# A change to a kernel

A Trainium2 kernel in raw Bass. Each change is traced through the code before it is run; then its result is given, and at the end why.

## The inputs

From the reference program:

~~~python
D_MODEL = 1024
BATCH = 1
SEQ = 1024
DEPTH = 2
DEC_BATCH = 8
DEC_SEQ = 8
PAST_LEN = 256
PAGE_SIZE = 128
N_A_LAYERS = DEPTH // 2
N_B_LAYERS = DEPTH - N_A_LAYERS
D_FF = 4 * D_MODEL
EPS = 1e-6
A_HEADS = 8
A_DK = D_MODEL // A_HEADS
A_DV = D_MODEL // A_HEADS
A_QK_W = A_HEADS * A_DK
A_V_W = A_HEADS * A_DV
A_CONV = 4
A_CHUNK = 64
A_CONV_W = 2 * A_QK_W + A_V_W
A_IN_W = A_CONV_W + A_V_W + 2 * A_HEADS
B_HEADS = 8
B_HD = D_MODEL // (2 * B_HEADS)
B_QK_W = B_HEADS * 2 * B_HD
B_V_W = B_HEADS * 2 * B_HD
ROPE_THETA = 500000.0
ROT_DIM = B_HD // 4
Q_BLOCK = 128
kernel_name = "yoco_gdn_diffattn_step"
~~~

The reference program's inputs, by name, type and shape:

~~~text
x_prompt: float32 [1, 1024, 1024]
x_sample: float32 [8, 8, 1024]
cache_k: float32 [20, 128, 8, 2, 64]
cache_v: float32 [20, 128, 8, 128]
page_table: int32 [8, 2]
state_delta: float32 [1, 8, 8, 128, 128]
state_conv: float32 [1, 8, 3, 3072]
ln_mix: float32 [2, 1024]
ln_mlp: float32 [2, 1024]
w_up: float32 [2, 1024, 4096]
w_down: float32 [2, 4096, 1024]
w_in_a: float32 [1, 1024, 4112]
conv_a: float32 [1, 4, 3072]
a_log: float32 [1, 8]
dt_bias: float32 [1, 8]
o_norm_a: float32 [1, 128]
w_out_a: float32 [1, 1024, 1024]
ln_kv: float32 [1024]
w_kv: float32 [1024, 2048]
k_norm: float32 [64]
w_q_b: float32 [1, 1024, 1024]
q_norm_b: float32 [1, 64]
lam_q1: float32 [1, 64]
lam_k1: float32 [1, 64]
lam_q2: float32 [1, 64]
lam_k2: float32 [1, 64]
subln_b: float32 [1, 128]
w_out_b: float32 [1, 1024, 1024]
~~~

## The kernel

This version passes the check below. Parts that the changes do not touch are left out, as marked.

~~~python
import math
import numpy as np
import concourse.bass as bass
from concourse import mybir
F32 = mybir.dt.float32
F32R = mybir.dt.float32r
BF16 = mybir.dt.bfloat16
I32 = mybir.dt.int32
ALU = mybir.AluOpType
ACT = mybir.ActivationFunctionType
AX = mybir.AxisListType
ds = bass.ds
P = 128
D = 1024
# ... lines 15 to 17 left out
NS = NB * NQ
# ... lines 19 to 25 left out
EPS = 1e-6
TAPS = 4
CONVW = 3 * D
U = SEQ // P + 1
UW = U * P
NG = 3
GW = 3 * P
LV = 7
HB = P // 2
B_HD = 64
# ... lines 36 to 40 left out
LAM_INIT = 0.8 - 0.6 * math.exp(-0.3)
NEG = -1e30
# ... lines 43 to 65 left out
class Steps:
    def __init__(self, nc, name, per=1):
        self.sem, self.per = nc.alloc_semaphore(name), per
    def at(self, i, k=None):
        v = i * self.per + (self.per if k is None else k)
        return max(v, 0) if isinstance(v, int) else v
# ... lines 72 to 80 left out
def program(nc, x_prompt, x_sample, cache_k, cache_v, page_table, state_delta, state_conv,
# ... lines 82 to 87 left out
    class Region:
        def __init__(self, at):
            self.at = at
        def tensor(self, name, shape, dt=F32):
            size = int(np.prod(shape[1:])) * (2 if dt == BF16 else 4)
            t = nc.alloc_sbuf_tensor_at(name, shape, dt, offset=base + self.at)
            self.at += (size + 31) // 32 * 32
            assert self.at <= top, (name, self.at, top)
            return t
    mem = Region(0)
    XH = mem.tensor("x_hi", [P, KC, TP], F32R)
    XL = mem.tensor("x_lo", [P, KC, TP], F32R)
# ... lines 100 to 105 left out
    IDENT = mem.tensor("ident", [P, P])
# ... lines 107 to 115 left out
    PS = nc.alloc_psum_tensor("ps", [P, 8, 512], F32)
# ... lines 117 to 127 left out
    def scale_slab(pool, s, g):
# ... lines 129 to 132 left out
        nc.gpsimd.tensor_tensor(RAW[s.slot][:, :, :], RAW[s.slot][:, :, :],
                                gain(g).unsqueeze(2).to_broadcast([P, KC, P]), ALU.mult).then_inc(w_scaled.sem, 1)
    def hi_slab(act, s):
        act.wait_ge(w_scaled.sem, w_scaled.at(s.n))
        act.wait_ge(w_used.sem, w_used.at(s.n - 2))
        nc.scalar.activation(WH[s.slot][:, :, :], RAW[s.slot][:, :, :], ACT.Copy).then_inc(w_hi.sem, 1)
# ... lines 139 to 142 left out
    def slab_products(s, bank, xh, xl, ks, chunks, cols=None, first=True, last=True):
# ... lines 144 to 173 left out
    HSA = keep.tensor("head_scalars_all", [P, H, 6, U])
    HS = keep.tensor("head_scalars", [P, 6, U])
    E8A = keep.tensor("sample_decay_all", [P, H, NB])
    E8 = keep.tensor("sample_decay", [P, NB])
    CWH = keep.tensor("conv_w_head", [P, TAPS, 3])
# ... lines 179 to 230 left out
    def start_tensor(pe):
# ... lines 232 to 245 left out
        nc.tensor.transpose(PS[:, 3, 0:44], PROWS[:, :], IDENT[0:44, 0:44]).then_inc(s_tr.sem, 1)
        pe.wait_ge(s_cp.sem, s_cp.at(0))
        nc.tensor.transpose(PS[:, 3, 0:96], CROWS[:, :], IDENT[0:96, 0:96]).then_inc(s_tr.sem, 1)
# ... lines 249 to 263 left out
    def start_scalar(act):
        exp_ln_set()
        for t in range(U):
# ... lines 267 to 275 left out
            for half in range(2):
                ins = nc.scalar.activation(XH[:, 4 * half:4 * half + 4, t * P:t * P + w],
                                           PS[:, b + half, :].rearrange("p (k c) -> p k c", k=4)[:, :, 0:w], ACT.Copy)
            ins.then_inc(t_hi.sem, 1)
        act.wait_ge(s_tr.sem, s_tr.at(0))
        nc.scalar.activation(PAR[:, :], PS[:, 3, 0:44], ACT.Copy).then_inc(s_cp.sem, 1)
        act.wait_ge(s_tr.sem, s_tr.at(1))
        nc.scalar.activation(CW[:, :, :, :].rearrange("p a b c -> p (a b c)"), PS[:, 3, 0:96], ACT.Copy).then_inc(s_cp.sem, 1)
        act.wait_ge(l_dv.sem, l_dv.at(1))
        nc.scalar.activation(LSC[:, 2:4], LSC[:, 0:2], ACT.Exp).then_inc(l_ac.sem, 1)
        act.wait_ge(l_pe.sem, l_pe.at(0))
        nc.scalar.activation(LAM[:, :], PS[:, 3, 0:2], ACT.Copy).then_inc(s_cp.sem, 1)
        act.wait_ge(s_tr.sem, s_tr.at(2))
        nc.scalar.activation(SCT[:, :, :, :, :].rearrange("p s h b w -> p (s h b w)").rearrange("p (k c) -> p k c", k=2),
                             PS[:, 4:6, 0:288], ACT.Copy).then_inc(s_cp.sem, 1)
    def start_vector(dve):
# ... lines 292 to 298 left out
        for t in range(U):
# ... lines 300 to 306 left out
            for half in range(2):
                c = (slice(None), slice(4 * half, 4 * half + 4), slice(t * P, t * P + w))
                ins = nc.vector.tensor_tensor(XL[c], PS[:, b + half, :].rearrange("p (k c) -> p k c", k=4)[:, :, 0:w],
                                              XH[c].bitcast(F32), ALU.subtract)
            ins.then_inc(t_lo.sem, 1)
# ... lines 312 to 323 left out
    QKV = [mem.tensor(f"{n}_t", [P, UW]) for n in "qkv"]
    ZS = mem.tensor("z_silu", [P, TP])
    QD = mem.tensor("q_decayed", [P, UW])
    a_lt = mem.at
    LT = mem.tensor("lower_t", [P, U, HB])
    LX = mem.tensor("lower_cross_t", [HB, U, HB])
    a_at = mem.at
    AT = mem.tensor("level_t", [P, 3, U, HB])
    a_t = mem.at
    TU = mem.tensor("inverse_pair", [P, 2, U, HB])
    a_u = mem.at
    UI = mem.tensor("inverse_t", [P, U, P])
    a_y = mem.at
    YY = mem.tensor("half_product", [P, U, HB])
    mem.at = a_y + UW * 4
    ATT = mem.tensor("attn_t", [P, U, P])
    a_k = mem.at
    KB = mem.tensor("k_scaled", [P, U, P])
    KD = mem.tensor("k_decayed", [P, U, P])
    VB = mem.tensor("v_scaled", [P, U, P])
    UU = [mem.tensor(f"u{i}", [P, P]) for i in range(2)]
    ST = [mem.tensor(f"state{i}", [P, P]) for i in range(2)]
    U8T = mem.tensor("u_sample_t", [P, P])
    OR = MIX[:, H - 1, :]
    U8 = mem.tensor("u_sample", [NS, P])
# ... lines 349 to 358 stand in the diff
    WBR = mem.tensor("w_ba_raw", [P, KC, P])
    WBH = mem.tensor("w_ba_hi", [P, KC, P], F32R)
    WBL = mem.tensor("w_ba_lo", [P, KC, P], F32R)
    BAF = mem.tensor("ba_features", [P, TP])
    BA = mem.tensor("ba", [P, U, 16])
    GT = [mem.tensor(f"gate{i}", [P, H, U]) for i in range(4)]
# ... lines 365 to 371 left out
    g_act = Steps(nc, "gate_scalar")
# ... lines 373 to 386 left out
    def gates_gpsimd(pool):
        pool.wait_ge(s_cp.sem, s_cp.at(0))
        pool.wait_ge(gp, 80)
        nc.gpsimd.tensor_tensor(WBR[:, :, :], WBR[:, :, :],
                                gain(G_MIX0).unsqueeze(2).to_broadcast([P, KC, P]), ALU.mult).then_inc(g_pool.sem, 1)
    def gates_tensor(pe):
# ... lines 393 to 409 left out
        for u in range(U):
            nc.tensor.matmul(PS[:, 5, u * H:(u + 1) * H], INC[:, 0 if u < U - 1 else 3, :], HSA[:, :, 0, u],
                             start=True, stop=True)
        for u in range(U):
            nc.tensor.matmul(PS[:, 6, u * H:(u + 1) * H], ONES[:, :] if u < U - 1 else BO8[:, :], HSA[:, :, 0, u],
# ... lines 415 to 418 left out
    def gates_scalar(act):
        act.wait_ge(g_pool.sem, g_pool.at(0))
        nc.scalar.activation(WBH[:, :, :], WBR[:, :, :], ACT.Copy).then_inc(g_act.sem, 1)
        act.wait_ge(t_bc.sem, t_bc.at(U - 1))
        nc.scalar.activation(RSTD[:, 0:SEQ].rearrange("p (a c) -> p a c", a=2), PS[:, 0:2, :], ACT.Ln,
                             scale=1.0 / D, bias=EPS).then_inc(n_ln.sem, 1)
        nc.scalar.activation(RSTD[:, SEQ:T], PS[:, 2, 0:NS], ACT.Ln, scale=1.0 / D, bias=EPS).then_inc(n_ln.sem, 1)
        act.wait_ge(n_ln.sem, n_ln.at(1))
        nc.scalar.activation(RSTD[:, 0:T], RSTD[:, 0:T], ACT.Exp, scale=-0.5).then_inc(n_rs.sem, 1)
        act.wait_ge(g_dve.sem, g_dve.at(4))
        nc.scalar.activation(GT[0][:, :, :], GT[0][:, :, :], ACT.Exp, scale=-1.0).then_inc(g_act.sem, 1)
        nc.scalar.activation(GT[2][:, :, :], GT[1][:, :, :], ACT.Abs).then_inc(g_act.sem, 1)
        act.wait_ge(g_act.sem, g_act.at(2))
        nc.scalar.activation(GT[2][:, :, :], GT[2][:, :, :], ACT.Exp, scale=-1.0).then_inc(g_act.sem, 1)
        act.wait_ge(g_act.sem, g_act.at(3))
# ... lines 434 to 440 stand in the diff
        nc.scalar.activation(E8A[:, :, :], PS[:, 7, 0:H * NB].rearrange("p (h b) -> p h b", b=NB),
                             ACT.Exp).then_inc(g_act.sem, 1)
    def gates_vector(dve):
        n = [0]
        def step(ins):
            ins.then_inc(g_dve.sem, 1)
            n[0] += 1
            dve.wait_ge(g_dve.sem, g_dve.at(n[0] - 1))
        dve.wait_ge(s_cp.sem, s_cp.at(3))
        dve.wait_ge(g_act.sem, g_act.at(0))
        step(nc.vector.tensor_tensor(WBL[:, :, :], WBR[:, :, :], WBH[:, :, :].bitcast(F32), ALU.subtract))
        step(nc.vector.memset(BA[:, :, :], 0.0))
# ... lines 453 to 461 left out
        step(nc.vector.tensor_copy(BA[0:NS, U - 1, :], PS[0:NS, 2, 3 * P - 2 * H:3 * P]))
        step(nc.vector.tensor_copy(GT[0][:, :, :], BA[:, :, 0:H].rearrange("p u h -> p h u")))
        step(nc.vector.tensor_tensor(GT[1][:, :, :], BA[:, :, H:2 * H].rearrange("p u h -> p h u"),
                                     ADT[:, 1, :].unsqueeze(2).to_broadcast([P, H, U]), ALU.add))
        dve.wait_ge(g_act.sem, g_act.at(5))
        step(nc.vector.tensor_scalar(GT[0][:, :, :], GT[0][:, :, :], 1.0, None, ALU.add))
        step(nc.vector.reciprocal(HSA[:, :, 1, :], GT[0][:, :, :]))
        step(nc.vector.scalar_tensor_tensor(GT[2][:, :, :], GT[1][:, :, :], 0.0, GT[2][:, :, :], ALU.max, ALU.add))
        step(nc.vector.tensor_tensor(GT[2][:, :, :], GT[2][:, :, :],
                                     ADT[:, 0, :].unsqueeze(2).to_broadcast([P, H, U]), ALU.mult))
        step(nc.vector.tensor_scalar(HSA[:, :, 0, :], GT[2][:, :, :], -1.0, None, ALU.mult))
        nc.vector.memset(HSA[NS:P, :, 0, U - 1:U], 0.0)
        step(nc.vector.memset(HSA[NS:P, :, 1, U - 1:U], 0.0))
        step(nc.vector.tensor_tensor(GZ[:, :, :], HSA[:, :, 0, U - 1:U].to_broadcast([P, H, NB]),
                                     BMF[:, :].unsqueeze(1).to_broadcast([P, H, NB]), ALU.mult))
        dve.wait_ge(g_pe.sem, g_pe.at(2))
# ... lines 478 to 485 stand in the diff
            nc.vector.memset(QKV[i][:, T:UW], 0.0)
        step(nc.vector.memset(QD[:, T:UW], 0.0))
        assert n[0] == 16, n[0]
    a_ev = Steps(nc, "conv_in_ready", 4)
    a_cw = Steps(nc, "conv_w_ready")
# ... lines 491 to 498 left out
    q_mu = Steps(nc, "qk_normed")
    o_sq = Steps(nc, "o_squared")
    o_pe = Steps(nc, "o_sums", 3)
    o_ln = Steps(nc, "o_rstd", 4)
    o_mu = Steps(nc, "o_gated", 2)
# ... lines 504 to 516 stand in the diff
    d_t0 = Steps(nc, "inverse_start", 3)
    NR = 3 * (LV - 1)
    d_py = Steps(nc, "half_product_ready", NR)
    d_yc = Steps(nc, "half_product_copied", NR)
    d_pz = Steps(nc, "join_ready", NR)
    d_tu = Steps(nc, "inverse_updated", NR)
# ... lines 523 to 527 left out
    d_uc = Steps(nc, "u_copied", U + 1)
    d_po = Steps(nc, "o_ready", U)
    d_oc = Steps(nc, "o_copied", U)
    d_ps = Steps(nc, "state_products", U)
# ... lines 532 to 535 left out
    def cols(u, n=1):
        return slice(u * P, (u + n) * P)
    def g3(t, G, n=3):
        return t[:, 3 * G:3 * G + n, :]
    def w3(t, G):
        return t[:, G * GW:(G + 1) * GW].rearrange("p (u c) -> p u c", u=3)
    def b3(bank, n=3):
        return PS[:, bank, 0:n * P].rearrange("p (u c) -> p u c", u=n)
# ... lines 544 to 547 left out
    def hcols(x, n=1):
        return slice(x * HB, (x + n) * HB)
    def gc(t, G, n=3):
        return t[:, 3 * G:3 * G + n, :].rearrange("p u c -> p (u c)")
    TI, UC = TU[:, 0], TU[:, 1]
# ... lines 553 to 577 left out
    def pe_norm(pe, steps, sq, ln, i, c):
        if c == 0:
            pe.wait_ge(sq.sem, sq.at(i))
        else:
            if c == 2:
                pe.wait_ge(ln.sem, ln.at(i, c - 1))
# ... lines 584 to 594 stand in the diff
                u = 3 * G + x
# ... lines 596 to 619 stand in the diff
            for x in range(3):
                for v in range(2):
                    r = half_rows(v)
                    mm = nc.tensor.matmul(PS[r, 7 - G % 2, hcols(x)], AT[r, 0, 3 * G + x, :], EYE[r, :],
                                          start=True, stop=True)
            mm.then_inc(d_pa.sem, 1)
    def delta_levels_tensor(pe, h):
        def half(r):
            L, G = r // 3 + 1, r % 3
            if L < LV - 1:
                pe.wait_ge(d_at.sem, d_at.at(h, 3 * L + G + 1))
# ... lines 631 to 636 stand in the diff
            pe.sem_inc(d_go, 1)
            for x in range(level_units(L, G)):
                u = 3 * G + x
                if L == LV - 1:
                    mm = nc.tensor.matmul(PS[HB:P, G, hcols(x)], LX[:, u, :], TI[0:HB, u, :], start=True, stop=True)
                    continue
                for v in range(2):
                    q = half_rows(v)
                    mm = nc.tensor.matmul(PS[q, G, hcols(x)], AT[q, L % 3, u, :], TI[q, u, :], start=True, stop=True)
            mm.then_inc(d_py.sem, 1)
        def join(r):
# ... lines 648 to 651 left out
            else:
                pe.wait_ge(d_sc.sem, d_sc.at(h))
# ... lines 654 to 656 left out
            for x in range(level_units(L, G)):
                u = 3 * G + x
                if L == LV - 1:
                    mm = nc.tensor.matmul(PS[0:HB, 3 + r % 2, hcols(x)], YY[HB:P, u, :], UC[HB:P, u, :],
# ... lines 661 to 674 left out
        for G in range(NG):
# ... lines 676 to 682 left out
    def scan_u(pe, h, t):
# ... lines 684 to 686 left out
        else:
            pe.wait_ge(d_uc.sem, d_uc.at(h, t))
# ... lines 689 to 693 left out
    def scan_o(pe, h, t):
        if t == 0:
            pe.wait_ge(d_am.sem, d_am.at(h))
        pe.wait_ge(d_uc.sem, d_uc.at(h, t + 1))
# ... lines 698 to 701 left out
        nc.tensor.matmul(PS[:, 4, 0:P], UU[t % 2][:, :], ATT[:, t, :], start=(t == 0), stop=True).then_inc(d_po.sem, 1)
        nc.tensor.matmul(PS[:, 5, 0:P], KD[:, t, :], UU[t % 2][:, :], start=True, stop=True).then_inc(d_ps.sem, 1)
    def scan_sample_u(pe, h):
        pe.wait_ge(d_uc.sem, d_uc.at(h, U - 1))
        pe.wait_ge(d_si, 16 * h + 16)
        last = U - 1
# ... lines 708 to 711 left out
        mm = nc.tensor.matmul(PS[:, 3, 0:NS], VB[:, last, :], UI[:, last, 0:NS], start=False, stop=True,
                              skip_group_check=True)
        mm.then_inc(d_pu.sem, 1)
    def scan_sample_o(pe, h):
        last = U - 1
        pe.wait_ge(d_uc.sem, d_uc.at(h, U))
        pe.wait_ge(d_oc.sem, d_oc.at(h, U - 1))
        nc.tensor.transpose(PS[:, 4, 0:P], U8T[:, :], IDENT[:, :]).then_inc(d_pu.sem, 1)
# ... lines 720 to 723 left out
        pe.wait_ge(d_uc.sem, d_uc.at(h))
        mm = nc.tensor.matmul(PS[:, 3, 0:NS], U8[:, :], ATT[0:NS, last, 0:NS], start=False, stop=True,
                              skip_group_check=True)
        mm.then_inc(d_po.sem, 1)
    def scan_sample_state(pe, h):
        last = U - 1
# ... lines 730 to 734 left out
        mm.then_inc(d_ps.sem, 1)
# ... lines 736 to 780 left out
    def tail_tensor(pe, h, g):
# ... lines 782 to 786 left out
        for s in range(3):
            mm = nc.tensor.transpose(PS[0:27, 7, cols(s)], TAIL[:, s, :], IDENT[:, :])
        mm.then_inc(a_tp.sem, 1)
    def act_norm(act, sq, pe_s, ln, i, src, scale):
        nc.scalar.activation(SQ[:, :], src, ACT.Square).then_inc(sq.sem, 1)
        for c in range(3):
            act.wait_ge(pe_s.sem, pe_s.at(i, c + 1))
            nc.scalar.activation(RN[:, c * GRP:(c + 1) * GRP], PS[:, 6 + c % 2, 0:GRP], ACT.Ln,
                                 scale=scale, bias=EPS).then_inc(ln.sem, 1)
        act.wait_ge(ln.sem, ln.at(i, 3))
        nc.scalar.activation(RN[:, :], RN[:, :], ACT.Exp, scale=-0.5).then_inc(ln.sem, 1)
    def silu(act, g, s, more=False):
        if s < 3:
            act.wait_ge(a_cv.sem, a_cv.at(3 * g + s))
            nc.scalar.activation(QKV[s][:, 0:T], QKV[s][:, 0:T], ACT.Silu).then_inc(a_si.sem, 1)
        else:
            act.wait_ge(a_ev.sem, a_ev.at(4 * g + 3))
            nc.scalar.activation(ZS[:, :], ZS[:, :], ACT.Silu).then_inc(a_si.sem, 1)
        if not more:
            exp_ln_set()
# ... lines 807 to 816 stand in the diff
            if r == 10:
                hi_slab(act, slab)
            act.wait_ge(d_py.sem, d_py.at(h, r + 1))
            if L == 1:
                act.wait_ge(d_kk.sem, d_kk.at(h))
            else:
                act.wait_ge(d_pz.sem, d_pz.at(h, r - 2))
            rows = slice(0, P) if L < LV - 1 else half_rows(1)
            nc.scalar.activation(gc(YY, G, n)[rows], PS[rows, G, 0:n * HB], ACT.Copy).then_inc(d_yc.sem, 1)
            if L == LV - 1:
                for v in range(2):
                    q = half_rows(v)
                    ins = nc.scalar.activation(g3(UI, G)[q, :, hcols(v)], UC[q, 3 * G:3 * G + 3, :], ACT.Copy)
                ins.then_inc(d_dc.sem, 1)
        for G in range(NG):
            act.wait_ge(d_pw.sem, d_pw.at(h, G + 1))
            act.wait_ge(d_py.sem, d_py.at(h))
            nc.scalar.activation(g3(WT, G), b3(G), ACT.Copy, scale=-1.0).then_inc(d_wc.sem, 1)
    def u_scalar(act, h, t):
        act.wait_ge(d_pu.sem, d_pu.at(h, t + 1))
        if t < U - 1:
            if t >= 2:
# ... lines 839 to 849 stand in the diff
            act.wait_ge(o_mu.sem, o_mu.at(h, 0))
        w = tile_width(t)
        nc.scalar.activation(OR[:, t * P:t * P + w],
                             PS[:, 4 if t < U - 1 else 3, 0:w], ACT.Copy).then_inc(d_oc.sem, 1)
    def delta_window_scalar(act, h, g):
        for s in range(4):
# ... lines 856 to 863 left out
            if g is not None and s == 2:
                act.wait_ge(a_si.sem, a_si.at(4 * g + 0))
                if h is not None:
                    act.wait_ge(d_at.sem, d_at.at(h))
                    act.wait_ge(d_py.sem, d_py.at(h))
                    act.wait_ge(q_mu.sem, q_mu.at(2 * h + 1))
                    act.wait_ge(d_pw.sem, d_pw.at(h))
                act_norm(act, q_sq, q_pe, q_ln, 2 * g, QKV[0][:, 0:TP], 1.0)
                silu(act, g, 1)
            if s == 3:
                if h is not None:
                    act.wait_ge(d_oc.sem, d_oc.at(h))
                    if g is not None:
                        act.wait_ge(q_mu.sem, q_mu.at(2 * g))
# ... lines 878 to 881 left out
                if g is not None:
                    act.wait_ge(a_tp.sem, a_tp.at(g))
                    act.wait_ge(a_to, 32 * g)
                    nc.scalar.activation(TAILT[:, :, :].rearrange("p s c -> p (s c)"), PS[0:27, 7, 0:GW],
                                         ACT.Copy).then_inc(a_tc.sem, 1)
                    act.wait_ge(a_si.sem, a_si.at(4 * g + 1))
                    if h is not None:
                        act.wait_ge(o_mu.sem, o_mu.at(h, 1))
                    else:
                        act.wait_ge(q_mu.sem, q_mu.at(2 * g))
                    act_norm(act, q_sq, q_pe, q_ln, 2 * g + 1, QKV[1][:, 0:TP], 1.0)
                    silu(act, g, 2, more=True)
                    silu(act, g, 3)
    def bc(col, n=P):
# ... lines 896 to 937 stand in the diff
                                    PS[:, 7 - G % 2, 0:3 * HB].rearrange("p (u c) -> p u c", u=3),
                                    EYE.unsqueeze(1).to_broadcast([P, 3, HB]), ALU.add).then_inc(d_t0.sem, 1)
# ... lines 940 to 946 stand in the diff
                dve.wait_ge(d_u0.sem, d_u0.at(h, G + 1))
                dve.wait_ge(d_t0.sem, d_t0.at(h, G + 1))
            else:
                dve.wait_ge(d_tu.sem, d_tu.at(h, r - 2))
            if L < LV - 1:
                pair = TU[:, :, 3 * G:3 * G + n, :].rearrange("p a u c -> p a (u c)")
                new = PS[:, 3 + r % 2, 0:6 * HB].rearrange("p (a c) -> p a c", a=2)[:, :, 0:n * HB]
                nc.vector.tensor_tensor(pair, new, pair, ALU.add).then_inc(d_tu.sem, 1)
            else:
                q = half_rows(0)
                nc.vector.tensor_copy(g3(UI, G, n)[q, :, hcols(1)],
                                      PS[q, 3 + r % 2, 0:n * HB].rearrange("p (u c) -> p u c", u=n)).then_inc(d_tu.sem, 1)
    def state_vector(dve, h, t):
        dve.wait_ge(d_ps.sem, d_ps.at(h, t + 1))
# ... lines 961 to 965 left out
        if t < U - 1:
            nc.vector.scalar_tensor_tensor(ST[(t + 1) % 2][:, :], ST[t % 2][:, :], HS[:, 5, t:t + 1], PS[:, 5, 0:P],
# ... lines 968 to 974 left out
    def conv_tap(dve, h, g, s, w):
        i = 3 * g + s
        if w == 0:
            dve.wait_ge(a_ev.sem, a_ev.at(4 * g + s))
            if s == 0 and h is not None:
                dve.wait_ge(d_kk.sem, d_kk.at(h))
                dve.wait_ge(d_tk.sem, d_tk.at(h))
        else:
            dve.wait_ge(a_cv.sem, a_cv.at(i, w))
        for out, src in ((QKV[s][:, 0:SEQ], RP[s % 2][:, w:w + SEQ]),
                         (QKV[s][:, SEQ:T].rearrange("p (b q) -> p b q", b=NB), RS[s % 2][:, :, w:w + NQ])):
            if w == 0:
                ins = nc.vector.tensor_scalar(out, src, CWH[:, w, s:s + 1], None, ALU.mult)
            else:
                ins = nc.vector.scalar_tensor_tensor(out, src, CWH[:, w, s:s + 1], out, ALU.mult, ALU.add)
        ins.then_inc(a_cv.sem, 1)
    def evacuate(dve, g, s):
        n = in_slab(g, s).n
        if s == 3:
            dve.wait_ge(o_mu.sem, o_mu.at(g - 1))
# ... lines 995 to 1020 left out
    def qk_normed(dve, g, s):
        dve.wait_ge(q_ln.sem, q_ln.at(2 * g + s))
        src = QKV[s][:, 0:TP]
        nc.vector.scalar_tensor_tensor(src, src, DH ** -0.5 if s == 0 else 1.0, RN[:, :], ALU.mult,
                                       ALU.mult).then_inc(q_mu.sem, 1)
    def delta_window_vector(dve, h, g):
# ... lines 1027 to 1030 left out
        for s in range(4):
# ... lines 1032 to 1041 left out
            if s == 3 and h is not None:
                o = MIX[:, ds(h, 1), :].rearrange("p a c -> p (a c)")
                dve.wait_ge(o_ln.sem, o_ln.at(h))
                nc.vector.tensor_tensor(OR[:, :], OR[:, :], RN[:, :], ALU.mult).then_inc(o_mu.sem, 1)
                dve.wait_ge(a_si.sem, a_si.at(4 * h + 3))
                dve.wait_ge(o_mu.sem, o_mu.at(h, 1))
                nc.vector.scalar_tensor_tensor(o, OR[:, :], PAR[:, C_ONORM:C_ONORM + 1], ZS[:, :], ALU.mult,
                                               ALU.mult).then_inc(o_mu.sem, 1)
# ... lines 1050 to 1061 left out
    def delta_main_gpsimd(pool, h):
        pool.wait_ge(d_pu.sem, d_pu.at(h, 0))
        for L in range(LV - 1):
            for G in range(NG):
                n = level_units(L, G)
                if L == 0:
                    pool.wait_ge(d_lt.sem, d_lt.at(h, 2 * G + 2))
# ... lines 1069 to 1077 left out
                if L == 3:
                    m = 0 if G < 2 else 1
                    nc.gpsimd.tensor_tensor(g3(ATT, G), g3(ATT, G), INC[:, m:m + 3, :], ALU.mult).then_inc(d_am.sem, 1)
                nc.gpsimd.tensor_tensor(AT[:, L % 3, 3 * G:3 * G + n, :], g3(LT, G, n),
                                        LMASK[:, L:L + 1, :].to_broadcast([P, n, HB]), ALU.mult).then_inc(d_at.sem, 1)
                if L == 0:
                    pool.wait_ge(d_at.sem, d_at.at(h, G + 1))
                    nc.gpsimd.tensor_tensor(UC[:, 3 * G:3 * G + 3, :], AT[:, 0, 3 * G:3 * G + 3, :],
                                            EYE.unsqueeze(1).to_broadcast([P, 3, HB]), ALU.add).then_inc(d_u0.sem, 1)
    def delta_window_gpsimd(pool, h, g):
        for s in range(4):
            if g is not None and s < 3:
                scale_slab(pool, in_slab(g, s + 1), G_MIX0)
            if s == 2 and h is not None:
                pool.wait_ge(d_po.sem, d_po.at(h))
                pool.wait_ge(d_si, 16 * h + 16)
                nc.gpsimd.tensor_tensor(SB8[:, :, :], SB8[:, :, :], bc(E8[:, :]), ALU.mult).then_inc(d_uz.sem, 1)
                pool.wait_ge(d_uc.sem, d_uc.at(h))
                pool.wait_ge(d_pz.sem, d_pz.at(h))
                nc.gpsimd.tensor_tensor(UZ[:, :, :], U8[:, :].unsqueeze(1).to_broadcast([NS, NB, P]),
                                        BM[:, :].unsqueeze(2).to_broadcast([NS, NB, P]), ALU.mult).then_inc(d_uz.sem, 1)
# ... lines 1099 to 1131 left out
    def delta_all_vector(dve):
# ... lines 1133 to 1135 left out
        def body(h):
            dve.wait_ge(q_mu.sem, q_mu.at(2 * h + 1))
# ... lines 1138 to 1173 left out
    class Proj:
# ... lines 1175 to 1197 left out
        def tensor(self, pe):
            def body(j):
                for s in range(2):
                    n = self.slab(j, s)
                    pe.wait_ge(w_lo.sem, w_lo.at(n.n))
                    pe.wait_ge(self.free.sem, self.free.at(2 * j + s - 2))
                    for k in range(KC):
                        if isinstance(j, int) and s == 0:
                            pe.wait_ge(self.lo.sem, self.lo.at(k))
                        mm = slab_products(n, 3 * s, OH, OL, [k], KC)
                    mm.then_inc(w_used.sem, 1)
            body(0)
            with pe.Fori(1, KC // 2) as j:
                body(j)
        def scalar(self, act):
            self.mix_ready(act)
            for k in range(KC):
                nc.scalar.activation(OH[:, k, :], MIX[:, k, :], ACT.Copy).then_inc(self.hi.sem, 1)
# ... lines 1216 to 1263 left out
    class Mlp:
# ... lines 1265 to 1321 left out
        def tensor(self, pe):
            def body(part, kind, g, par, s, n, o, op, u, up, d, after):
                first = part == "head" and s == 0
                pe.wait_ge(w_lo.sem, w_lo.at(n.n))
                if kind == "up":
                    pe.wait_ge(self.free.sem, self.free.at(o - 2))
                    for k in range(KC):
                        if first:
                            self.before.x_ready(pe, k)
                        mm = slab_products(n, 3 * op, XH, XL, [k], KC)
                    mm.then_inc(w_used.sem, 1)
                    if first:
                        pe.wait_ge(self.before.sums.sem, self.before.sums.at(KC - 1))
                        for c in range(3):
                            if c == 2:
                                pe.wait_ge(self.rs.sem, self.rs.at(0, 1))
                            nc.tensor.matmul(PS[:, 6 + c % 2, 0:WIDTH[c]], ONES[:, :], SQA[:, c * GRP:c * GRP + WIDTH[c]],
                                             start=True, stop=True).then_inc(self.ss.sem, 1)
                    return
                if s == 0:
                    pe.wait_ge(self.lo.sem, self.lo.at(4 * g + 3))
                for a in range(2):
                    pe.wait_ge(self.free.sem, self.free.at(o + a - 2))
                    mm = slab_products(n, 3 * ((op + a) % 2), HID[par][0], HID[par][1], range(4), 4,
                                       cols=slice(a * P, (a + 1) * P))
                    mm.then_inc(self.half.sem if a == 0 else w_used.sem, 1)
            self.run(pe, body)
        def scalar(self, act):
            def body(part, kind, g, par, s, n, o, op, u, up, d, after):
                if after != "next" or not self.last:
                    hi_slab(act, Next(n))
                if part == "head" and s == 0:
                    exp_ln_set()
                    for c in range(3):
                        act.wait_ge(self.ss.sem, self.ss.at(0, c + 1))
                        nc.scalar.activation(RSTD[:, c * GRP:c * GRP + WIDTH[c]], PS[:, 6 + c % 2, 0:WIDTH[c]], ACT.Ln,
                                             scale=1.0 / D, bias=EPS).then_inc(self.rs.sem, 1)
                    act.wait_ge(self.rs.sem, self.rs.at(0, 3))
                    nc.scalar.activation(RSTD[:, 0:T], RSTD[:, 0:T], ACT.Exp, scale=-0.5).then_inc(self.rs.sem, 1)
# ... lines 1361 to 1472 left out
    NT = SEQ // P
# ... lines 1474 to 1538 left out
    def att_sync(sp):
# ... lines 1540 to 1559 left out
        def key_pages(h, before=None):
# ... lines 1561 to 1580 left out
        def body(j, a):
            h = 2 * j + a
            last = is_head(j, a, H - 1)
# ... lines 1584 to 1691 left out
        mm = nc.tensor.matmul(PS[:, 6, SUMS:SUMS + w], ONES[:, :], SQO[p % 2][:, 0:w], start=True, stop=i == NT)
# ... lines 1693 to 1723 left out
    def att_tensor(pe):
        pe.wait_ge(mlp0.free.sem, mlp0.free.at(95))
        att_first_head_tensor(pe)
        def body(j, a):
            h = 2 * j + a
            first, last = is_head(j, a, 0), is_head(j, a, H - 1)
# ... lines 1730 to 1885 left out
    def att_rstd(act, h, s):
        i = 2 * h + s
        act.wait_ge(b_ln.sem, b_ln.at(i, 3))
        nc.scalar.activation(RNB[:, :], RNB[:, :], ACT.Exp, scale=-0.5,
                             bias=0.0 if s == 0 else -0.5 * math.log(B_HD)).then_inc(b_ln.sem, 1)
    def att_out(act, h, p):
# ... lines 1892 to 1895 left out
        nc.scalar.activation(OTB[p % 2][:, 0:w], PS[:, 6, 0:w], ACT.Copy).then_inc(b_oc.sem, 1)
        nc.scalar.activation(SQO[p % 2][:, 0:w], PS[:, 6, 0:w], ACT.Square).then_inc(b_oc.sem, 1)
    def att_out_rstd(act, h, p):
        w = tile_width(out_tile(p))
        act.wait_ge(b_os.sem, b_os.at(h, p + 1))
        nc.scalar.activation(RNO[p % 2][:, 0:w], PS[:, 6, SUMS:SUMS + w], ACT.Ln, scale=2.0 ** -64 / P,
                             bias=EPS * 2.0 ** -64 if out_tile(p) == NT else 0.0).then_inc(b_on.sem, 1)
        act.wait_ge(b_on.sem, b_on.at(h, 2 * p + 1))
        nc.scalar.activation(RNO[p % 2][:, 0:w], RNO[p % 2][:, 0:w], ACT.Exp, scale=-0.5,
                             bias=math.log(1.0 - LAM_INIT) - 32 * math.log(2.0)).then_inc(b_on.sem, 1)
    def att_scalar(act):
        exp_ln_set()
        for c in range(3):
            act.wait_ge(b_sum.sem, b_sum.at(0, c + 1))
            nc.scalar.activation(RSTD[:, c * GRP:c * GRP + WIDTH[c]], PS[:, 6 + c % 2, 0:WIDTH[c]], ACT.Ln,
                                 scale=1.0 / D, bias=EPS).then_inc(b_rs.sem, 1)
        act.wait_ge(b_rs.sem, b_rs.at(0, 3))
        nc.scalar.activation(RSTD[:, 0:T], RSTD[:, 0:T], ACT.Exp, scale=-0.5).then_inc(b_rs.sem, 1)
# ... lines 1914 to 1924 left out
        def body(j, a):
            h = 2 * j + a
            first, last = is_head(j, a, 0), is_head(j, a, H - 1)
            def cache_keys(r):
# ... lines 1929 to 1931 left out
                nc.scalar.activation(KCT[:, 4 * r:4 * r + 4, :].rearrange("p n c -> p (n c)"), PS[:, 4 + r % 2, :],
                                     ACT.Copy).then_inc(b_pc.sem, 1)
            def to_token(dst, banks_of, ready, done, out_sem):
# ... lines 1935 to 1937 left out
                for g in range(3):
                    act.wait_ge(ready.sem, ready.at(h, g + 1))
                    b = banks_of[g]
                    if g < 2:
                        nc.scalar.activation(dst[:, 3 * g:3 * g + 3, :], b3(b), ACT.Copy).then_inc(done.sem, 1)
                    else:
                        nc.scalar.activation(dst[:, 6:8, :], b3(b, 2), ACT.Copy)
                        nc.scalar.activation(dst[0:NS, 8, :], PS[0:NS, b, 2 * P:3 * P], ACT.Copy).then_inc(done.sem, 1)
# ... lines 1946 to 1973 left out
            def probs_t(i):
# ... lines 1975 to 1981 left out
                nc.scalar.activation(dst, src, ACT.Copy).then_inc(b_tc.sem, 1)
# ... lines 1983 to 1986 left out
            nc.scalar.activation(PTS[0:NS, 2, :], PS[0:NS, 5, 2 * NS:3 * NS], ACT.Copy).then_inc(b_sc.sem, 1)
# ... lines 1988 to 2053 left out
    def att_vector(dve):
        def constants():
# ... lines 2056 to 2060 left out
            nc.vector.tensor_copy(IDB[:, :], IDENT[:, :]).then_inc(b_ct.sem, 1)
# ... lines 2062 to 2112 left out
        def body(j, a):
            h = 2 * j + a
            first, last = is_head(j, a, 0), is_head(j, a, H - 1)
# ... lines 2116 to 2118 left out
            for m in range(2):
# ... lines 2120 to 2122 left out
                ins = nc.vector.tensor_copy(
                    QZ[r, :].rearrange("p (b c) -> p b c", b=NB)[:, :, m * NS:m * NS + NQ],
                    q.rearrange("p (b q) -> p b q", b=NB))
            ins.then_inc(b_qz.sem, 1)
# ... lines 2127 to 2160 left out
            combine(0)
            n = 1 - a
            def unit(index, s, g, bank):
                dve.wait_ge(b_un.sem, b_un.at(h, index + 1))
                unit_out(n, s, g, bank)
            def last_unit(s, bank):
# ... lines 2167 to 2172 stand in the diff
                    if i == 0:
# ... lines 2174 to 2181 stand in the diff
                    combine(i + 1)
                if i == 5:
                    mix(h, SAMPLE_AT)
                if i >= 2:
                    mix(h, i - 2 if i <= 4 else i - 1)
                if not last:
                    if i == 0:
                        lo_slab(dve, att_slab(j, a + 1, 1))
                        unit(1, 0, 1, 5)
                    elif i == 1:
                        unit(2, 1, 0, 5)
                    elif i == 2:
                        unit(3, 1, 1, 5)
                    elif i == 3:
                        normed(n, h + 1, 0)
                        last_unit(1, 5)
                    elif i == 4:
# ... lines 2199 to 2201 left out
                    elif i == 5:
# ... lines 2203 to 2336 left out
~~~

## The check

Each version is built for the chip and then run in the instruction-level simulator with its race detector on. The run must end, and the outputs must be finite and agree with the reference within bounds. A version can fail by a data race, a semaphore race, a deadlock, NaN or inf, wrong values, a read of memory that it has not written, or a refusal by the build. The simulator fills memory that was never written with NaN and refuses most reads of bytes that still belong to an earlier tile.

## Change 1, to the kernel above

~~~diff
--- before.py
+++ after.py
@@ -349,10 +349,9 @@
     assert mem.at <= top - 12288, (mem.at, top - 12288)
     SB8 = Region(a_lt).tensor("state_sample", [P, NB, P])
     SQ = Region(a_at).tensor("squares", [P, TP])
-    EC = Region(a_t).tensor("exp_cg", [P, UW])
     WT = Region(a_t).tensor("w_t", [P, U, P])
     DT = Region(a_u).tensor("decay_t", [P, UW])
-    KBT = Region(a_y).tensor("k_beta_t", [P, UW])
+    DB = Region(a_y).tensor("decay_beta_t", [P, UW])
     UZ = Region(a_y).tensor("u_by_batch", [NS, NB, P])
     RN = Region(a_k).tensor("head_rstd", [P, TP])
     mem = Region(a_lt)
@@ -434,7 +433,8 @@
         nc.scalar.activation(GT[2][:, :, :], GT[2][:, :, :], ACT.Ln, bias=1.0).then_inc(g_act.sem, 1)
         nc.scalar.activation(ADT[:, 0, :], ADT[:, 0, :], ACT.Exp).then_inc(g_act.sem, 1)
         act.wait_ge(g_dve.sem, g_dve.at(13))
-        nc.scalar.activation(GT[0][:, :, :], HSA[:, :, 2, :], ACT.Exp).then_inc(g_act.sem, 1)
+        nc.scalar.activation(HSA[:, :, 0, :], GT[0][:, :, :], ACT.Ln).then_inc(g_act.sem, 1)
+        nc.scalar.activation(HSA[:, :, 3, :], HSA[:, :, 2, :], ACT.Exp).then_inc(g_act.sem, 1)
         nc.scalar.activation(HSA[:, :, 4, :], GT[3][:, :, :], ACT.Exp).then_inc(g_act.sem, 1)
         nc.scalar.activation(HSA[:, :, 5, :], PS[:, 6, 0:U * H].rearrange("p (u h) -> p h u", h=H),
                              ACT.Exp).then_inc(g_act.sem, 1)
@@ -478,8 +478,9 @@
         step(nc.vector.tensor_copy(HSA[:, :, 2, :], PS[:, 5, 0:U * H].rearrange("p (u h) -> p h u", h=H)))
         step(nc.vector.tensor_tensor(GT[3][:, :, :], PS[:, 6, 0:U * H].rearrange("p (u h) -> p h u", h=H),
                                      HSA[:, :, 2, :], ALU.subtract))
-        dve.wait_ge(g_act.sem, g_act.at(9))
-        step(nc.vector.tensor_tensor(HSA[:, :, 3, :], HSA[:, :, 1, :], GT[0][:, :, :], ALU.mult))
+        dve.wait_ge(g_act.sem, g_act.at(10))
+        step(nc.vector.tensor_scalar(HSA[:, :, 0, :], HSA[:, :, 0, :], -1.0, None, ALU.mult))
+        nc.vector.memset(HSA[NS:P, :, 0, U - 1:U], NEG)
         for i in range(2):
             nc.vector.memset(RP[i][:, 0:TAPS - 1], 0.0)
         for i in range(3):
@@ -504,13 +505,14 @@
     d_hs = Steps(nc, "head_scalars")
     d_pg = Steps(nc, "gate_bcast", 3)
     d_ex = Steps(nc, "decay_exp", 6)
+    d_ec = Steps(nc, "cg_exp", 3)
     d_df = Steps(nc, "cg_differences", 3)
-    d_qk = Steps(nc, "qk_gated", 6)
     d_lt = Steps(nc, "kk_qk_decayed", 6)
     d_am = Steps(nc, "attention_masked", 3)
     d_kk = Steps(nc, "kk_products", 3)
     d_tk = Steps(nc, "kv_transposed", 3)
-    d_sc = Steps(nc, "kv_scaled", 3)
+    d_sc = Steps(nc, "k_scaled", 3)
+    d_vk = Steps(nc, "k_decayed_and_v_copied", 3)
     d_at = Steps(nc, "level_masked", 3 * (LV - 1))
     d_u0 = Steps(nc, "inverse_t_start", 3)
     d_pa = Steps(nc, "level0_transposed", 3)
@@ -584,11 +586,9 @@
         b = 6 + c % 2
         nc.tensor.matmul(PS[:, b, 0:GRP], ONES[:, :], SQ[:, c * GRP:(c + 1) * GRP],
                          start=True, stop=True).then_inc(steps.sem, 1)
+    KK_BANK, QK_BANK, VT_BANK = (3, 5, 7), (4, 6, 3), (4, 5, 6)
     def delta_pre_tensor(pe, h):
         pe.wait_ge(d_hs.sem, d_hs.at(h))
-        for u in range(U):
-            nc.tensor.matmul(PS[:, 3 + u // 3, cols(u % 3)], HS[:, 1, u:u + 1].to_broadcast([P, P]), IDENT[:, :],
-                             start=True, stop=True)
         for G in range(NG):
             pe.wait_ge(a_ev.sem, a_ev.at(4 * h + 3, G + 1 + G // 2))
             for x in range(3):
@@ -596,24 +596,29 @@
                 mm = nc.tensor.matmul(PS[:, G, cols(x)], HS[:, 2, u:u + 1].to_broadcast([P, P]), IDENT[:, :],
                                       start=True, stop=True)
             mm.then_inc(d_pg.sem, 1)
+        pe.wait_ge(q_mu.sem, q_mu.at(2 * h + 1))
+        for G in range(NG):
+            if G == 2:
+                pe.wait_ge(d_lt.sem, d_lt.at(h, 1))
+            for other, bank in ((1, KK_BANK[G]), (0, QK_BANK[G])):
+                for x in range(3):
+                    c = cols(3 * G + x)
+                    mm = nc.tensor.matmul(PS[:, bank, cols(x)], QKV[1][:, c], QKV[other][:, c], start=True, stop=True)
+            mm.then_inc(d_kk.sem, 1)
         pe.wait_ge(a_si.sem, a_si.at(4 * h + 2))
         for G in range(NG):
-            pe.wait_ge(d_qk.sem, d_qk.at(h, 2 * G + 2))
+            pe.wait_ge(d_ec.sem, d_ec.at(h, G + 1))
+            pe.wait_ge(d_lt.sem, d_lt.at(h, G + 2))
             for x in range(3):
                 u = 3 * G + x
                 nc.tensor.transpose(PS[:, G, cols(x)], QKV[1][:, cols(u)], IDENT[:, :])
-                mm = nc.tensor.transpose(PS[:, 3 + G, cols(x)], QKV[2][:, cols(u)], IDENT[:, :])
+                mm = nc.tensor.transpose(PS[:, VT_BANK[G], cols(x)], QKV[2][:, cols(u)], IDENT[:, :])
             mm.then_inc(d_tk.sem, 1)
-            if G > 0:
-                pe.wait_ge(d_lt.sem, d_lt.at(h, 2 * G))
-            for x in range(3):
-                u = 3 * G + x
-                nc.tensor.matmul(PS[:, 6, cols(x)], QKV[1][:, cols(u)], KBT[:, cols(u)], start=True, stop=True)
-                mm = nc.tensor.matmul(PS[:, 7, cols(x)], QKV[1][:, cols(u)], QKV[0][:, cols(u)], start=True, stop=True)
-            mm.then_inc(d_kk.sem, 1)
         for G in range(NG):
             pe.wait_ge(d_at.sem, d_at.at(h, G + 1))
             pe.wait_ge(d_lt.sem, d_lt.at(h))
+            if G == 1:
+                pe.wait_ge(d_vk.sem, d_vk.at(h))
             if G == 2:
                 pe.wait_ge(d_t0.sem, d_t0.at(h, 1))
             pe.sem_inc(d_go, 1)
@@ -631,6 +636,7 @@
             if L == 1:
                 pe.wait_ge(d_t0.sem, d_t0.at(h, G + 1))
                 pe.wait_ge(d_sc.sem, d_sc.at(h, G + 1))
+                pe.wait_ge(d_vk.sem, d_vk.at(h, G + 1))
             else:
                 pe.wait_ge(d_tu.sem, d_tu.at(h, r - 2))
                 pe.wait_ge(d_yc.sem, d_yc.at(h, r - 2))
@@ -807,10 +813,27 @@
     def delta_main_scalar(act, h, slab):
         act.wait_ge(d_pu.sem, d_pu.at(h, 0))
         for G in range(NG):
+            act.wait_ge(d_df.sem, d_df.at(h, G + 1))
+            for x in range(3):
+                u = 3 * G + x
+                ins = nc.scalar.activation(DB[:, cols(u)], DT[:, cols(u)], ACT.Exp, bias=HS[:, 0, u:u + 1])
+            ins.then_inc(d_ex.sem, 1)
+            c = slice(G * GW, (G + 1) * GW)
+            act.wait_ge(d_ex.sem, d_ex.at(h, 2 * G + 1))
+            nc.scalar.activation(DT[:, c], DT[:, c], ACT.Exp).then_inc(d_ex.sem, 1)
+        for G in range(NG):
             act.wait_ge(d_pg.sem, d_pg.at(h, G + 1))
-            act.wait_ge(d_df.sem, d_df.at(h, G + 1))
-            nc.scalar.activation(DT[:, G * GW:(G + 1) * GW], DT[:, G * GW:(G + 1) * GW], ACT.Exp).then_inc(d_ex.sem, 1)
-            nc.scalar.activation(EC[:, G * GW:(G + 1) * GW], PS[:, G, 0:GW], ACT.Exp).then_inc(d_ex.sem, 1)
+            nc.scalar.activation(QD[:, G * GW:(G + 1) * GW], PS[:, G, 0:GW], ACT.Exp).then_inc(d_ec.sem, 1)
+        for G in range(NG):
+            act.wait_ge(d_tk.sem, d_tk.at(h, G + 1))
+            if G == 0:
+                act.wait_ge(o_mu.sem, o_mu.at(h, 0))
+            nc.scalar.activation(g3(VB, G), b3(VT_BANK[G]), ACT.Copy)
+            act.wait_ge(d_sc.sem, d_sc.at(h, G + 1))
+            for x in range(3):
+                u = 3 * G + x
+                ins = nc.scalar.activation(KD[:, u, :], PS[:, G, cols(x)], ACT.Copy, scale=HS[:, 4, u:u + 1])
+            ins.then_inc(d_vk.sem, 1)
         for r in range(NR):
             L, G = r // 3 + 1, r % 3
             n = level_units(L, G)
@@ -839,11 +862,11 @@
                 act.wait_ge(d_ps.sem, d_ps.at(h, t - 1))
             else:
                 act.wait_ge(d_ps.sem, d_ps.at(h, 0))
-            nc.scalar.activation(UU[t % 2][:, :], PS[:, 3, 0:P], ACT.Copy).then_inc(d_uc.sem, 1)
+            nc.scalar.activation(UU[t % 2][:, :], PS[:, 3, 0:P], ACT.Copy, scale=HS[:, 1, t:t + 1]).then_inc(d_uc.sem, 1)
         else:
             nc.scalar.activation(U8T[:, :], PS[:, 3, 0:P], ACT.Copy).then_inc(d_uc.sem, 1)
             act.wait_ge(d_pu.sem, d_pu.at(h))
-            nc.scalar.activation(U8[:, :], PS[0:NS, 4, 0:P], ACT.Copy).then_inc(d_uc.sem, 1)
+            nc.scalar.activation(U8[:, :], PS[0:NS, 4, 0:P], ACT.Copy, scale=HS[0:NS, 1, t:t + 1]).then_inc(d_uc.sem, 1)
     def o_scalar(act, h, t):
         act.wait_ge(d_po.sem, d_po.at(h, t + 1))
         if t == 0:
@@ -896,42 +919,34 @@
         return col.unsqueeze(2).to_broadcast([P, col.shape[1], n])
     def delta_main_vector(dve, h, slab):
         dve.wait_ge(d_pu.sem, d_pu.at(h, 0))
-        for G in range(NG):
+        def differences(G):
             dve.wait_ge(d_pg.sem, d_pg.at(h, G + 1))
             for x in range(3):
                 u = 3 * G + x
                 ins = nc.vector.tensor_scalar(DT[:, cols(u)], PS[:, G, cols(x)], HS[:, 2, u:u + 1], 0.0,
                                               ALU.subtract, ALU.min)
             ins.then_inc(d_df.sem, 1)
-        dve.wait_ge(d_po.sem, d_po.at(h, 0))
-        dve.wait_ge(d_ps.sem, d_ps.at(h, 0))
-        for G in range(NG):
-            c = slice(G * GW, (G + 1) * GW)
-            dve.wait_ge(d_ex.sem, d_ex.at(h, 2 * G + 2))
-            if G == 0:
-                dve.wait_ge(q_mu.sem, q_mu.at(2 * h + 1))
-            nc.vector.tensor_tensor(QD[:, c], QKV[0][:, c], EC[:, c], ALU.mult).then_inc(d_qk.sem, 1)
-            nc.vector.tensor_tensor(KBT[:, c], QKV[1][:, c], PS[:, 3 + G, 0:GW], ALU.mult).then_inc(d_qk.sem, 1)
+        differences(0)
+        differences(1)
         dve.wait_ge(d_so, 32 * h)
         for G in range(NG):
-            u0 = 3 * G
             dve.wait_ge(d_kk.sem, d_kk.at(h, G + 1))
+            dve.wait_ge(d_ex.sem, d_ex.at(h, 2 * G + 2))
+            kk = b3(KK_BANK[G])
             for v in range(2):
                 q = half_rows(v)
-                nc.vector.tensor_tensor(g3(LT, G)[q], b3(6)[q, :, hcols(v)], w3(DT, G)[q, :, hcols(v)], ALU.mult)
+                nc.vector.tensor_tensor(g3(LT, G)[q], kk[q, :, hcols(v)], w3(DB, G)[q, :, hcols(v)], ALU.mult)
             q = half_rows(0)
-            nc.vector.scalar_tensor_tensor(g3(LX, G), b3(6)[q, :, hcols(1)], -1.0, w3(DT, G)[q, :, hcols(1)], ALU.mult,
+            nc.vector.scalar_tensor_tensor(g3(LX, G), kk[q, :, hcols(1)], -1.0, w3(DB, G)[q, :, hcols(1)], ALU.mult,
                                            ALU.mult).then_inc(d_lt.sem, 1)
-            nc.vector.tensor_tensor(g3(ATT, G), b3(7), w3(DT, G), ALU.mult).then_inc(d_lt.sem, 1)
+            nc.vector.tensor_tensor(g3(ATT, G), b3(QK_BANK[G]), w3(DT, G), ALU.mult).then_inc(d_lt.sem, 1)
+            if G == 0:
+                differences(2)
+        for G in range(NG):
             dve.wait_ge(d_tk.sem, d_tk.at(h, G + 1))
             if G == 0:
                 dve.wait_ge(o_mu.sem, o_mu.at(h, 0))
-            nc.vector.tensor_tensor(g3(KB, G), b3(G), bc(HS[:, 3, u0:u0 + 3]), ALU.mult)
-            nc.vector.tensor_tensor(g3(KD, G), b3(G), bc(HS[:, 4, u0:u0 + 3]), ALU.mult)
-            nc.vector.tensor_tensor(g3(VB, G), b3(3 + G), bc(HS[:, 1, u0:u0 + 3]), ALU.mult).then_inc(d_sc.sem, 1)
-        dve.wait_ge(d_lt.sem, d_lt.at(h))
-        nc.vector.memset(UI[HB:P, :, 0:HB], 0.0)
-        nc.vector.memset(UI[0:HB, U - 1, HB:P], 0.0)
+            nc.vector.tensor_tensor(g3(KB, G), b3(G), bc(HS[:, 3, 3 * G:3 * G + 3]), ALU.mult).then_inc(d_sc.sem, 1)
         for G in range(NG):
             dve.wait_ge(d_pa.sem, d_pa.at(h, G + 1))
             nc.vector.tensor_tensor(TI[:, 3 * G:3 * G + 3, :],
@@ -940,7 +955,15 @@
         for r in range(NR):
             L, G = r // 3 + 1, r % 3
             n = level_units(L, G)
-            if r == 12:
+            if r == 1:
+                dve.wait_ge(d_lt.sem, d_lt.at(h))
+                nc.vector.memset(UI[HB:P, :, 0:HB], 0.0)
+                nc.vector.memset(UI[0:HB, U - 1, HB:P], 0.0)
+            elif 4 <= r < 7:
+                c = slice((r - 4) * GW, (r - 3) * GW)
+                dve.wait_ge(d_ec.sem, d_ec.at(h, r - 3))
+                nc.vector.tensor_tensor(QD[:, c], QD[:, c], QKV[0][:, c], ALU.mult)
+            elif r == 12:
                 lo_slab(dve, slab)
             dve.wait_ge(d_pz.sem, d_pz.at(h, r + 1))
             if L == 1:
@@ -2167,6 +2190,8 @@
                 dve.wait_ge(w_used.sem, w_used.at(att_slab(j, a + 1, s).n))
                 unit_out(n, s, 2, bank)
             for i in range(NT):
+                if i == 6 and not last:
+                    unit(4, 2, 0, 7)
                 if i + 1 < NT:
                     maxima(i + 1)
                 if not last:
@@ -2174,8 +2199,6 @@
                         unit(0, 0, 0, 7)
                     elif i == 1:
                         last_unit(0, 7)
-                    elif i == 6:
-                        unit(4, 2, 0, 7)
                     elif i == 7:
                         unit(5, 2, 1, 7)
                 if i + 1 < NT:
~~~

### Trace

1. Inventory of the diff.
 - Buffers: EC (at a_t) and KBT (at a_y) go; DB [P,UW] arrives at a_y.
 - gates_scalar: `HSA[:, :, 0, :]` becomes Ln(GT[0]), HSA slot 3 becomes Exp(slot 2); one more g_act increment.
 - gates_vector: waits g_act.at(10), negates slot 0, memsets its padded rows to NEG.
 - Semaphores: d_ec (3) and d_vk (3) added, d_qk removed, d_sc now only for KB.
 - PE pre: the beta broadcast goes; KK in banks 3,5,7, QK in 4,6,3, V transposes in 4,5,6; new waits.
 - PE half: extra d_vk wait.
 - ACT main: DB, DT, QD, VB and KD produced there. u_scalar: scale HS slot 1.
 - DVE main: differences interleaved, LT/LX from DB, KB only, UI memsets at r==1, QD product at r 4..6.
 - Attention: unit(4,2,0,7) moves ahead of maxima(7).

2. Gate counts. DVE steps from the end of the old code: QD memset 15, slot 3 product 14, GT[3] 13, HSA2 copy 12, GZ 11, down to WBL 0. The new negation takes place 14, so 16 still holds. g_act: WBH 0, three at 1..3, Ln 4, ADT 5, then Ln 6, Exp 7, 8, 9, E8A 10. `g_act.at(10)` is therefore E8A, the last. Counts agree.

3. Does the Ln overwrite slot 0 while someone reads it? It waits g_dve.at(13). That DVE step reads banks 5 and 6 after g_pe.at(2), so the matmuls reading slot 0 are complete; GZ is step 11. GT[0] holds 1+exp(-b) from step 5 and is no longer overwritten. Ln gives -ln beta; the negation gives ln beta. Padded rows (NS=64 to 128) hold Ln 2 and then NEG, after a step wait. Finite throughout.

4. Algebra. Old L_ij = beta_i k_i.k_j decay. DB has partition j, so `bias=HS[:, 0, u:u+1]` gives L'_ij = beta_j k_i.k_j decay. With u = beta w, (I + M diag(beta)) w = v - exp(cg) k S. VB is plain v, KB uses HS slot 3 = exp(cg), and UU and U8 are scaled by slot 1, whose partition is the token. U8T is feature-major and stays unscaled; the scale lands after its transpose, at `U8[:, :], PS[0:NS, 4, 0:P]`. Consistent. Padded rows of K and V are zero from `memset(QKV[i][:, T:UW], 0.0)`, so losing beta=0 there matters nothing.
 exp(-1e30) saturates to 0. Scale and bias as per-partition operands are what ACTIVATE takes, as the Trainium skill states on ScalarE.

5. Is HS slot 0 loaded per head? The copy from HSA is left out; HS and HSA both have six slots. ACT now reads HS late, in U8's copy; the copy for the next head is not printed either, so no fault can be drawn.

6. Cycle check, head h. DVE: differences(0), (1), needing d_pg 1 and 2. ACT G=0: d_df 1, DB (three), d_ex 1, waits it, DT, d_ex 2. DVE G=0: d_kk 1, d_ex 2, LT, LX (d_lt 1), ATT (d_lt 2), differences(2), d_df 3. PE G=2 waits d_lt(h,1), already met. DVE G=1 needs d_ex 4; G=2 needs d_kk 3 and d_ex 6, which needs d_df 3, given. ACT then does QD for three G (d_ec 1..3). PE transposes need d_ec and d_lt 2,3,4. DVE KB needs d_tk; ACT needs d_tk, then d_sc. PE pa G=1 needs d_vk(h), which needs d_tk 3 and d_sc 3, both earlier. No cycle.

7. PSUM, bank by bank.
 - Bank 3: KK G0, then QK G2 after d_lt 1; that increment is on LX, the last reader of KK G0, DVE being FIFO.
 - Bank 4: QK G0 read by ATT (d_lt 2); V G0 waits `d_lt.at(h, G + 2)` = 2.
 - Bank 5: KK G1 ends at d_lt 3; V G1 waits 3.
 - Bank 6: QK G1 ends at d_lt 4; V G2 waits 4. pa G=1 reuses it after d_vk(h).
 - Bank 7: KK G2; pa G=0 waits full d_lt.
 - Banks 0..2: ACT reads cg after all d_df, so never beside differences; the K transpose waits d_ec, which on ACT follows d_df 3. KB on DVE and KD on ACT read one bank, kept apart by `act.wait_ge(d_sc.sem, d_sc.at(h, G + 1))`. half at L==1 waits d_sc and d_vk.
 - Before KK: banks 6, 7 were last read by the norm's Ln on ACT; q_mu(2h+1) follows q_ln in full. Banks 3..5 were formerly written after d_hs alone, and now later in PE's order.
 PSUM needs guarding between engines by bank and quadrant, the Trainium skill says; every pair above has a wait.

8. Removed waits: d_po(h,0), d_ps(h,0), the two d_qk, the old d_lt(2G), and DVE's q_mu(2h+1), which PE now waits for before KK. ATT, formerly behind d_po, now follows d_kk(h,G+1); KD follows d_tk. PE completes matmuls in program order, so both follow the previous head's scan if that scan is issued before delta_pre. QD on ACT: the window's `act.wait_ge(d_oc.sem, d_oc.at(h))` covers every previous output, hence QD's readers. DB lies over UZ, which scan_sample_state reads: DB waits d_df, behind d_pg on PE. The call order of PE's window and pre is left out; the printed names put the window first.

9. Other aliasing at a_y: does YY overwrite DB before DVE has read it? YY waits d_py(h,1); PE passed `d_lt.at(h)` before any half. Closed. RN sits at a_k inside KB only; KB is written on DVE after the normed k. DT over UI: the zero memsets at r==1 wait d_lt(h), after the last DT read; differences wait d_pu(h,0), so the old UI is free. EC's removal leaves a_t to TU and WT.

10. QD's product carries no increment. DVE r=4,5,6 waits d_ec 1,2,3 and multiplies; the d_tu update of the same round follows on FIFO DVE. PE half(9) waits d_tu(h,7), seven updates, r=6 included, long before scan_o reads QD. QKV[0] is next written by conv_tap, on DVE itself, in the later window, after DVE's own `d_tu.at(h, r - 2)` wait at r=9 has covered the products of r 4..6. Safe.

11. VB and KD reach the scan through d_vk, which PE waited in full at pa. UU's scale operand is in SBUF, a [P,1] column. Nothing grows in SBUF.

12. Attention: can unit(4) before maxima(7) stall? It waits b_un(h,5). A cycle would need PE to issue that unit behind work depending on maxima(7). PE's order is left out; no printed line ties them. On DVE, bank 7 was last read by last_unit(0,7) at i==1.

13. Weighing. No printed fault survives. The riskiest new access is ACT's KD read of bank G beside DVE's KB read, closed by the d_sc wait; next is DB over UZ, resting on PE order. Remaining doubt lies in unseen lines: HS loading and the attention order. The forecast is a pass.

Verdict before the run: it passes the check (chance of passing: 80 in 100).

### Result

The version passed the check.

## Why change 1 passed

A near version failed with a data race:

~~~text
PsumBankConflict: PSUM bank conflict (core 0): Activation READ(ps) and the earlier DVE READ(ps) both use PSUM bank 0, partitions 0-31, and nothing orders them: the earlier instruction is DVE instruction #144 and engine Activation is only synchronized with DVE instructions through #135.
Prior Instruction I-18113 : DVE TensorTensor wait:S[o_gated]>=0 out=[dt.float32@k_scaled_106_set:[[1152, 128], [1, 384]]] in=[dt.float32@ps_set:[[4096, 128], [1, 384]], dt.float32@head_scalars_84_set+27:[[54, 128], [1, 3], [0, 128]]] op=AluOpType.mult  update:S[k_scaled]++1
[cut]
~~~

From that version to this one:

~~~diff
--- before.py
+++ after.py
@@ -830,4 +830,5 @@
                 act.wait_ge(o_mu.sem, o_mu.at(h, 0))
             nc.scalar.activation(g3(VB, G), b3(VT_BANK[G]), ACT.Copy)
+            act.wait_ge(d_sc.sem, d_sc.at(h, G + 1))
             for x in range(3):
                 u = 3 * G + x
~~~

The near version breaks at bank G after the K transposes. Before the change DVE made both KB and KD from it, in one queue. Now DVE reads it for KB and Activation reads it for KD. `d_tk` releases both engines, so it does not order them against each other.

The added `act.wait_ge(d_sc.sem, d_sc.at(h, G + 1))` does: `d_sc` is incremented by that same KB instruction, so KD starts only once KB's read is complete.

The near version differs by this line alone. Its message names the pair: an Activation READ of bank 0, partitions 0-31, against I-18113, the DVE TensorTensor that writes `k_scaled` and increments `k_scaled`. Activation was synchronized with DVE only through #135, while that instruction is #144. Bank 0 means G = 0.

The rule comes from the message and from the Trainium skill's PSUM page: two engines on one bank and quadrant collide even when both only read. The page's chip runs raised the error for a ScalarE read with a VectorE read, so the near fault could matter there too; this kernel on a chip is not run.

Other bank reuses carry printed waits too: `d_lt.at(h, G + 2)` before the V transposes, `d_vk.at(h)` before bank 6 is taken again.

The trace in hindsight. The forecast was right. Step 7 decided it: it named KB on DVE and KD on ACT reading one bank and closed the pair with the `d_sc` wait, the very line the near version lacks.

Step 8 is false in "the two d_qk": one `d_qk` wait line was removed, `d_qk.at(h, 2 * G + 2)`; two is the number of increments per G. Step 3 is false in "That DVE step reads banks 5 and 6": step 13, the subtraction into `GT[3]`, reads bank 6 and `HSA[:, :, 2, :]`, while bank 5 is read by step 12; the conclusion holds, as both come after `g_pe.at(2)`.

Steps 5, 8 and 12 rested on left-out lines: the HS copy, the PE call order and the attention order on PE. The pass settles these three doubts for the simulator only.

To carry over. When a change moves one of two PSUM readers to another engine, check that a wait on the first reader's own completion orders them: a shared wait on the producer does not, and two reads of one bank and quadrant still collide.
